# A change to a kernel

A Trainium2 kernel in raw Bass. Each change is traced through the code before it is run; then its result is given, and at the end why.

## The inputs

From the reference program:

~~~python
D_MODEL = 1024
BATCH = 1
SEQ = 256
DEPTH = 2
N_EVEN = (DEPTH + 1) // 2
N_ODD = DEPTH // 2
RMS_EPS = 1e-6
SSM_GROUP = 16
SSM_GROUPS = D_MODEL // SSM_GROUP
SSM_STATE = 64
SSM_CHUNK = 128
DT_MIN = 1e-3
DT_MAX = 1e-1
MLA_HEADS = 16
MLA_NOPE = 64
MLA_ROPE = 32
MLA_V = 64
MLA_QK = MLA_NOPE + MLA_ROPE
MLA_Q_RANK = 384
MLA_KV_RANK = 256
ROPE_THETA = 10000.0
Q_BLOCK = 128
FFN_DIM = 2816
N_EXPERTS = 8
TOP_K = 2
EXPERT_DIM = 1792
kernel_name = 'hybrid_s5_mla_moe_sandwich_adaln'
~~~

The reference program's inputs, by name, type and shape:

~~~text
x: float32 [1, 256, 1024]
c: float32 [1, 1024]
positions: int32 [1, 256]
norm_g: float32 [2, 4, 1024]
w_ada: float32 [2, 1024, 6144]
b_ada: float32 [2, 6144]
ssm_a_re: float32 [1, 64, 64]
ssm_a_im: float32 [1, 64, 64]
ssm_log_dt: float32 [1, 64]
ssm_b_re: float32 [1, 64, 64, 16]
ssm_b_im: float32 [1, 64, 64, 16]
ssm_c_re: float32 [1, 64, 16, 64]
ssm_c_im: float32 [1, 64, 16, 64]
ssm_d: float32 [1, 1024]
ssm_w_glu: float32 [1, 1024, 2048]
ffn_w_in: float32 [1, 1024, 5632]
ffn_w_out: float32 [1, 2816, 1024]
mla_w_in: float32 [1, 1024, 672]
mla_q_norm: float32 [1, 384]
mla_kv_norm: float32 [1, 256]
mla_w_uq: float32 [1, 384, 1536]
mla_w_ukv: float32 [1, 256, 2048]
mla_w_o: float32 [1, 1024, 1024]
moe_w_router: float32 [1, 1024, 8]
moe_b_router: float32 [1, 8]
moe_w_in: float32 [1, 8, 1024, 3584]
moe_w_out: float32 [1, 8, 1792, 1024]
~~~

## The kernel

This version passes the check below. Parts that the changes do not touch are left out, as marked.

~~~python
import math
from contextlib import ExitStack
import numpy as np
import concourse.bass as bass
from concourse import mybir
F32, F32R, I32, U32 = mybir.dt.float32, mybir.dt.float32r, mybir.dt.int32, mybir.dt.uint32
ALU, ACT, AX = mybir.AluOpType, mybir.ActivationFunctionType, mybir.AxisListType
P = 128
D = 1024
DT = D // P
SEQ = 256
TT = SEQ // P
EPS = 1e-6
NG, GH, NS, L = 64, 16, 64, 8
NJ = SEQ // L
GI = NG // 2
Y_ORDER = (0, 1, 4, 5, 2, 3, 6, 7)
FFN, NE, ED, FB = 2816, 8, 1792, 256
# ... lines 19 to 21 left out
QR, KR = 384, 256
PROJ = QR + KR + ROPE
HALF = ROPE // 2
SCALE = QK ** -0.5
NEG = -1e30
RING = 6
# ... lines 28 to 38 left out
def raw_stream():
# ... lines 40 to 42 left out
    ada = list(range(24, 48))
# ... lines 44 to 57 left out
V_MOE = V_MLA + 12
V_ALL = V_MOE + 3 * MSTEPS * NE
RAW_OF_ADA = {n: r for r, (k, n) in enumerate(STREAM) if k == "ada"}
RAW_OF_W = {n: r for r, (k, n) in enumerate(STREAM) if k == "w"}
# ... lines 62 to 72 left out
def program(nc, x_in, c_in, pos_in, norm_g, w_ada, b_ada, a_re, a_im, log_dt, b_re, b_im, c_re, c_im, d_in,
# ... lines 74 to 76 left out
    with ctx:
        KB = 1024
        BASE = 16512
        def at(name, shape, kb, dtype=F32):
            return nc.alloc_sbuf_tensor_at(name, shape, dtype, offset=BASE + int(kb * KB))
# ... lines 82 to 90 left out
        M = at("s5_chunk_map", [P, NG, P], 64)
        S = at("s5_state", [P, 2, GI, NJ], 104)
        O = at("s5_out_map", [P, 2, GI, L + 1, GH], 112)
        TAB = at("s5_phase", [P, 2, GI, NJ], 148)
        XN0 = at("xn0", [P, TT, D], 156)
        U = at("s5_u", [P, NG, NJ], 156)
        RTMP = at("s5_rtmp", [P, 2, 512], 164)
        R8T = at("s5_r8", [P, GI, NJ], 168)
        TMP = at("s5_tmp", [P, GI, NJ], 172)
        STRIPS = [at("s5_strip_a", [P, 2, 4, P], 180), at("s5_strip_b", [P, 2, 4, P], 176)]
        RBLKS = [at("s5_rblk_a", [P, 2, 4, L, GH], 180), at("s5_rblk_b", [P, 2, 4, L, GH], 143)]
# ... lines 102 to 109 stand in the diff
        PW = at("a_pow", [P, 2, GI, L + 1], 176)
        PWR = at("a_pow_rev", [P, 2, GI, L], 132.5)
        SM = at("s5_small", [P, 36, GI], 134.5)
        ROWS = at("param_rows", [96, P], 139)
        AROWS = at("a_rows", [96, 2, NS], 139.5)
# ... lines 115 to 118 left out
        AH = at("act_hi", [P, DT, SEQ], 160, F32R)
        AL = at("act_lo", [P, DT, SEQ], 168, F32R)
        H32 = at("act_f32", [P, DT, SEQ], 176)
# ... lines 122 to 131 left out
        MROW = at("mod_rows", [4, 2, 256], 198)
# ... lines 133 to 172 left out
        IDENT = at("ident", [P, P], kc)
        VEC = at("vec_t", [P, 88], kc + .5)
        MOD = at("mod_t", [P, NSEC, DT], kc + .875)
        CS = at("rope_cs", [P, 2, TT, HALF], kc + 1.25)
        ST = at("stats", [P, 32], kc + 1.5)
# ... lines 178 to 182 left out
        PS = ctx.enter_context(nc.psum_tensor("ps", [P, 8, 512], F32))
# ... lines 184 to 195 left out
        EPSC = at("eps_c", [P, 1], kc + 3.125 + .1875)
        WSL = at("slot_w", [P, 1], kc + 3.125 + .28125)
# ... lines 198 to 201 left out
        raw_in = [sem(f"raw_in{i}") for i in range(RING)]
# ... lines 203 to 205 left out
        def sems(text):
            return [sem(n) for n in text.split()]
        ada_used, hi_done, lo_done, unit_used = sems("ada_used hi_done lo_done unit_used")
        at_ok, ident_ok, iota_ok, rows_in, a_in, bn_in, cn_in, x_ld, pos_ld = sems(
            "at_ok ident_ok iota_ok rows_in a_in bn_in cn_in x_ld pos_ld")
        vec_ps, vec_ok, ldt_ok, at_ps, ct_ps, ct_ok, cact_ok, cb_ok = sems(
# ... lines 212 to 224 stand in the diff
        x_out, p_sb, p_rt, p_nrm, p_ps, p_f32, p_hi, p_lo = sems(
            "x_out p_sb p_rt p_nrm p_ps p_f32 p_hi p_lo")
        cs_arg, cs_ok, q_sb, q_rope, k_rope, kf_ok, vv_ok = sems(
            "cs_arg cs_ok q_sb q_rope k_rope kf_ok vv_ok")
        qk_ps, qk_sb, s_mm, s_max, e_ok, pn_ok, pt_ps, pt_sb, o_mm, o_hi, o_lo = sems(
            "qk_ps qk_sb s_mm s_max e_ok pn_ok pt_ps pt_sb o_mm o_hi o_lo")
        rc_in, tri_ok, lgt_mm, lgt_sb, lg_ps, td_ok, te_ok, msk_ok, pos_ps, hot_ok, ovf_ok = sems(
            "rc_in tri_ok lgt_mm lgt_sb lg_ps td_ok te_ok msk_ok pos_ps hot_ok ovf_ok")
        g_mm, g_f32, g_hi, g_lo, e_silu, e_prod, t_ps, t_hi, t_lo, pt1_ps, pt1_sb, ysb_ok, sc_mm, acc_ok = sems(
            "g_mm g_f32 g_hi g_lo e_silu e_prod t_ps t_hi t_lo pt1_ps pt1_sb ysb_ok sc_mm acc_ok")
        v_in = [sem(f"v_in{i}") for i in range(2)]
        v_used, v_hot, v_gps, v_x, v_gu, v_silu, v_prod, v_tps, v_t, v_y, v_sc, v_acc = sems(
# ... lines 237 to 255 left out
        def wait_raw(eng, r):
            eng.wait_ge(raw_in[r % RING], RAW_COUNT[r])
        def step_piece(kind, s, w_in2, w_out2):
            if kind == "C":
                return "p (k n) -> p k n", dict(k=2), w_out2[s * FB:(s + 1) * FB, :].rearrange("(k p) n -> p k n", p=P)
            half = "AB".index(kind)
            src = w_in2.rearrange("(k p) (g n) -> p k g n", p=P, g=2)
# ... lines 263 to 299 left out
        def wait_raw_moe(eng, i, m):
# ... lines 301 to 304 left out
            eng.wait_ge(raw_in[r % RING], i * grows + (RAW_COUNT[r] - grows))
# ... lines 306 to 310 left out
        def map_slot(g):
            return g // GI * 16 + g // 16 % 2 * GI + g % 16
        def m_blocks(eng, part, rows):
            eng.wait_ge(m_zero, 1)
            eng.wait_ge(strip_ok, 2 * part + 2)
            for i in rows:
                for c4 in range(4):
                    p0 = 32 * c4 + GH * (c4 % 2)
                    eng.dma_start(M[GH * i:GH * (i + 1), 32 * part + c4:32 * part + 32:4, GH * i:P],
                                  STRIPS[part][p0:p0 + GH, :, :, 0:(L - i) * GH].rearrange("p x b n -> p (x b) n")).then_inc(m_in[part], 16)
        @block.sync
        def _(sp):
            r0 = 0
            for src in (norm_g.rearrange("l i (t p) -> (l i t) p", p=P), d_in.rearrange("(t p) -> t p", p=P),
# ... lines 325 to 327 left out
                sp.dma_start(ROWS[r0:r0 + n, :], src).then_inc(rows_in, 16)
                r0 += n
            sp.dma_start(XN0[:, :, :], x_in[0].rearrange("(t p) n -> p t n", p=P)).then_inc(x_ld, 16)
            def load(slot, n):
                form, dims, src = unit_source(n)
                dst = RAW[:, slot, 0:unit_width(n)]
                dst = dst.rearrange(form, **dims) if dims else dst
                for g in range(dims.get("g", 1)):
                    part = (dst[:, :, g, :], src[:, :, g, :]) if "g" in dims else (dst, src)
                    sp.dma_start(*part).then_inc(raw_in[slot], 16)
            looped = 6 * MSTEPS - 1
            for r, (kind, n) in enumerate(STREAM[:RAW_OF_W[V_MOE + looped]]):
# ... lines 340 to 347 stand in the diff
                    src = w_ada[s // 6, 2 * kk * P:2 * (kk + 1) * P, (s % 6) * D:(s % 6 + 1) * D]
                    sp.dma_start(RAW[:, slot, :].rearrange("p (k n) -> p k n", k=2),
                                 src.rearrange("(k p) n -> p k n", p=P)).then_inc(raw_in[slot], 16)
                else:
                    load(slot, n)
            with sp.Fori(1, NE // 2) as i:
                for m in range(-1, looped):
                    sp.wait_ge(lo_done, moe_at(i, m - RING + 1))
                    slot = (RAW_OF_W[V_MOE] + m) % RING
                    tau, q = divmod(m + 1, 3)
                    j, s = divmod(tau - q // 2, MSTEPS)
                    if q < 2:
                        src = moe_in[bass.ds(i * 2 + j, 1), :, :].rearrange("o (k p) (g n) -> p (o k) g n", p=P, g=2)
                        dst = RAW[:, slot, :].rearrange("p (k g n) -> p k g n", k=4, g=2)
                        for g in range(2):
                            sp.dma_start(dst[:, :, g, :], src[:, 4 * q:4 * q + 4, g, s * FB:(s + 1) * FB])\
                                .then_inc(raw_in[slot], 16)
                    else:
                        src = moe_out[bass.ds(i * 2 + j, 1), s * FB:(s + 1) * FB, :].rearrange("o (k p) n -> p (o k) n", p=P)
                        sp.dma_start(RAW[:, slot, :].rearrange("p (k n) -> p k n", k=2), src).then_inc(raw_in[slot], 16)
            sp.wait_ge(lo_done, V_ALL - RING)
            load(RAW_OF_W[V_ALL - 1] % RING, V_ALL - 1)
            def pass_weights(e, k):
                w_e = moe_in[bass.ds(e, 1), :, :].rearrange("o (k p) (g n) -> p (o k) g n", p=P, g=2)
                wo_e = moe_out[bass.ds(e, 1), :, :].rearrange("o (s k p) n -> s p (o k) n", k=2, p=P)
                for s in range(MSTEPS):
                    if s == 0:
                        sp.wait_ge(v_hot, k * 3 + 1)
                    elif s >= 2:
                        sp.wait_ge(v_used, k * MSTEPS + s - 1)
# ... lines 378 to 380 left out
                    sp.dma_start(VDN[:, s % 2, :, :], wo_e[s, :, :, :]).then_inc(v_in[s % 2], 16)
            most = most_crowded(sp)
            sp.wait_ge(lo_done, V_ALL)
# ... lines 384 to 390 left out
        def _(pool):
            chain = [0]
            def link_(ins):
                link(pool, pch, chain, ins)
            link_(pool.memset(IDENT[:, :], 0.0))
            pool.affine_select(out=IDENT[:, :], in_=IDENT[:, :], compare_op=ALU.not_equal, fill=1.0, base=0,
                               pattern=[[-1, P]], channel_multiplier=1).then_inc(ident_ok, 1)
            for g2 in range(2):
# ... lines 399 to 411 stand in the diff
            pool.tensor_copy(IOTA[:, :], IOTI[:, :])
            for i in range(HALF):
                pool.memset(INVF[:, i:i + 1], float(np.float32(10000.0) ** np.float32(-i / HALF)))
            pool.memset(EPSC[:, :], EPS).then_inc(iota_ok, 1)
            def section_rows(s):
                if s >= 2:
                    wait_section_free(pool, s - 2)
                l, kind = divmod(s, 6)
                pool.dma_start(BROW[:, s % 2, :], b_ada[l, kind * D:(kind + 1) * D].rearrange("(c n) -> c n", c=4))\
                    .then_inc(bias_in[s % 2], 16)
                pool.dma_start(NROW[:, s % 2, :], norm_g[l, 1 if kind == 2 else 3, :].rearrange("(c n) -> c n", c=4))\
                    .then_inc(bias_in[s % 2], 16)
            def gate_store(s):
                pool.wait_ge(mrow_ok, s + 1)
                pool.dma_start(scr_gate[GATES.index(s), :].rearrange("(c n) -> c n", c=4), MROW[:, s % 2, :])\
                    .then_inc(gate_out[GATES.index(s)], 16)
# ... lines 428 to 435 stand in the diff
            pool.wait_ge(yt_ok, DT)
            pool.wait_ge(gate_out[0], 16)
            pool.dma_start(GROW[:, :], scr_gate[0, :].partition_broadcast(P)).then_inc(gate_in, 16)
            section_rows(6)
            pool.wait_ge(res_ok, TT)
            pool.wait_ge(gate_out[1], 16)
            pool.dma_start(GROW[:, :], scr_gate[1, :].partition_broadcast(P)).then_inc(gate_in, 16)
            for s in range(7, NSEC):
                section_rows(s)
# ... lines 445 to 462 left out
        def _(pe):
            mm, tr = nc.tensor.matmul, nc.tensor.transpose
# ... lines 465 to 475 left out
            tr(PS[:, 2, 0:85], ROWS[0:85, :], IDENT[0:85, 0:85]).then_inc(vec_ps, 1)
            pe.wait_ge(a_in, 48)
            pe.wait_ge(ldt_ok, 1)
            tr(PS[:, 3, 0:96], AROWS[:, :, :].rearrange("a g p -> a (g p)"), IDENT[0:96, 0:96]).then_inc(at_ps, 1)
            def c_rows():
                pe.wait_ge(cn_in, 64)
                for c in range(2):
                    for k in range(4):
                        last = tr(PS[:, c, k * P:(k + 1) * P], CN[:, c, k, :, :].rearrange("a x p -> a (x p)"), IDENT[:, :])
                    last.then_inc(ct_ps, 1)
            def ada_bank(s):
                return 4 + s % 2 if s < 6 else 6 + s % 2
            def ada(n):
                s, kk = divmod(n, 4)
                wait_raw(pe, RAW_OF_ADA[n])
                if n == 0:
                    pe.wait_ge(cb_ok, 1)
                if kk == 0 and s >= 2 and s not in (6, 7):
                    old = s - 2
                    pe.wait_ge(wide_ok, old + 1)
                    if old not in GATES:
                        pe.wait_ge(mod_ok, sum(1 for i in range(old + 1) if i not in GATES))
                for k in range(2):
                    for c4 in range(4):
                        last = mm(PS[32 * c4:32 * c4 + 32, ada_bank(s), 0:256], CB[:, 2 * kk + k, :],
                                  RAW[:, RAW_OF_ADA[n] % RING, k * D + c4 * 256:k * D + (c4 + 1) * 256],
                                  start=kk == 0 and k == 0, stop=kk == 3 and k == 1)
                last.then_inc(ada_used, 1)
# ... lines 504 to 509 left out
            def r_round(r):
                for c in range(2):
                    n = 2 * r + c
                    pe.wait_ge(rblk_ok, n + 1)
                    if n >= 2:
                        pe.wait_ge(rt_ok, n - 1)
                    for q in range(4):
                        last = tr(PS[:, 6 + c, q * P:(q + 1) * P],
                                  RBLKS[r % 2][:, c, q, :, :].rearrange("p t h -> p (t h)"), IDENT[:, :])
                    last.then_inc(rt_ps, 1)
# ... lines 520 to 529 left out
            def norm_0():
                pe.wait_ge(n_tok, TT)
                pe.wait_ge(ct_ok, 2)
                for dt in range(DT):
                    for tt in range(TT):
                        last = tr(PS[:, dt // 2, (dt % 2) * SEQ + tt * P:(dt % 2) * SEQ + (tt + 1) * P],
                                  XN0[:, tt, dt * P:(dt + 1) * P], IDENT[:, :])
                    if dt % 2:
# ... lines 538 to 543 stand in the diff
                            for c4 in range(4):
                                last = mm(PS[32 * c4:32 * c4 + 32, r, a * SEQ:(a + 1) * SEQ].rearrange("p (d j) -> p d j", d=DT),
                                          SHIFT[32 * r:32 * r + 32, a, GH - GH * b:3 * GH - GH * b],
                                          UT[32 * r:32 * r + 32, :, 2 * c4 + b, :], start=b == 0, stop=b == 1)
                last.then_inc(u_ps, 1)
            def state_inputs(hf):
                for gi in range(16 * hf, 16 * hf + 16):
# ... lines 551 to 554 left out
                last.then_inc(v_ps, 1)
            def strips(part):
                pe.wait_ge(o_ok, (4, 9)[part])
                if part:
                    pe.wait_ge(strip_ok, 2)
                for gq in range(4):
                    for c in range(2):
                        for g2 in range(2):
                            for c4 in range(4):
                                gi = 16 * part + 4 * gq + c4
                                half = slice(g2 * NS, (g2 + 1) * NS)
                                last = mm(PS[32 * c4:32 * c4 + 32, 6 + g2, gq * P:(gq + 1) * P],
                                          BB[half, c, gi - gi % 2:gi - gi % 2 + 2, :].rearrange("p g h -> p (g h)"),
                                          O[half, c, gi, 0:L, :].rearrange("p t h -> p (t h)"), start=c == 0, stop=c == 1)
# ... lines 569 to 578 stand in the diff
                           M[96:P, 0:16, 0:32], start=True, stop=False)
                pe.wait_ge(m_in[hf], 16 * 32)
                dts = (2 * hf, 2 * hf + 1)
                for dt in dts:
                    for a in range(2):
# ... lines 584 to 590 stand in the diff
                    for a in range(2):
                        for c in range(2):
                            for g2 in range(2):
                                for c4 in range(4):
# ... lines 595 to 643 stand in the diff
                    pe.wait_ge(glu_ok, TT * (n - 1))
                for half in range(2):
                    v = V_GLU + 2 * n + half
                    wait_unit(v)
                    w = unit(v, "p (k n) -> p k n", k=4)
                    for tt in range(TT):
                        for k in range(4):
                            kt = 4 * half + k
                            if n == 0 and tt == 0:
                                pe.wait_ge(zl_ok, Y_ORDER.index(kt) + 1)
# ... lines 654 to 700 left out
            cols = ((0, QR), (QR, PROJ))
# ... lines 702 to 751 left out
            def head_scores(h):
# ... lines 753 to 757 left out
                mm(PS[:, 2 + b, P:3 * P], QKT[:, b, 0, P:], QKT[:, b, 1, :], start=True, stop=True).then_inc(s_mm, 1)
# ... lines 759 to 766 left out
            def head_values(h):
# ... lines 768 to 773 left out
                mm(dst[:, P:], VV[:, 1, h, :], PTB[:, b, SEQ:], start=False, stop=True).then_inc(o_mm, 1)
# ... lines 775 to 812 left out
            mm(PS[:, 4, 2 * NE:3 * NE], ONES[:, :], MSK[:, 1, :], start=False, stop=True).then_inc(pos_ps, 1)
# ... lines 814 to 872 left out
            def expert_pair(i, first, last_pair):
                for tau in range(2 * MSTEPS):
# ... lines 875 to 880 left out
                    for half, m in enumerate((a, b)):
                        pe.wait_ge(lo_done, moe_at(i, m) + 1)
                        if s == 0:
                            pe.wait_ge(g_lo, e * 2 + half + 1)
# ... lines 885 to 943 left out
        def _(act):
            chain = [0]
            def link_(ins):
                link(act, ach, chain, ins)
            af, cp = nc.scalar.activation, ACT.Copy
            done = [0]
            def split_to(v_end):
                while done[0] < v_end:
                    v = done[0]
                    slot, w = v % RING, unit_width(v)
                    wait_raw(act, RAW_OF_W[v])
                    if v >= RING:
                        act.wait_ge(unit_used, v - RING + 1)
                    af(HI[:, slot, 0:w], RAW[:, RAW_OF_W[v] % RING, 0:w], cp).then_inc(hi_done, 1)
# ... lines 958 to 962 left out
            for c, cc in enumerate((c_re, c_im)):
                for x in range(2):
                    act.dma_start(CN[:, c, :, x, :], cc[x * GI:(x + 1) * GI, :, :]
                                  .rearrange("(k g) h p -> (g h) k p", k=4)).then_inc(cn_in, 16)
            act.wait_ge(at_ok, 1)
            af(SM[:, 0, :], AT[:, 64:96], ACT.Exp).then_inc(dt_ok, 1)
            act.wait_ge(tre_ok, 1)
            af(SM[:, 18, :], SM[:, 1, :], ACT.Exp)
            af(SM[:, 19, :], SM[:, 1, :], ACT.Tanh, scale=0.5)
            af(SM[:, 20, :], SM[:, 1, :], ACT.Exp, scale=float(L)).then_inc(fun_ok, 1)
            act.wait_ge(vec_ok, 1)
# ... lines 974 to 979 stand in the diff
                        act.wait_ge(res_ok, (m - 1) * TT + tt + 1)
                    last = af(junk[:, tt, :], src[:, tt, :], ACT.Square, accum_out=ST[:, tt:tt + 1])
                last.then_inc(n_ss, 1)
                act.wait_ge(n_ss, m + 1)
                af(ST[:, 6:8], ST[:, 0:2], ACT.Sqrt, bias=EPSC[:, :], scale=1.0 / D).then_inc(n_rt, 1)
# ... lines 985 to 987 left out
            def wide(s):
                act.wait_ge(ada_used, 4 * (s + 1))
                if s >= 2:
                    act.wait_ge(row_in[s % 2], 16 * (s // 2))
                af(WIDE[:, s % 2, :], PS[:, (4 if s < 6 else 6) + s % 2, 0:256], cp).then_inc(wide_ok, 1)
                act.wait_ge(wide_ok, s + 1)
                if s >= 2:
                    wait_section_free(act, s - 2)
                act.dma_start(MROW[:, s % 2, :], WIDE[0:P:32, s % 2, :]).then_inc(row_in[s % 2], 16)
            def rt_copy(n):
                act.wait_ge(rt_ps, n + 1)
                af(RTC[n % 2][:, 4 * (n // 2):4 * (n // 2) + 4, :].rearrange("p g s -> p (g s)"), PS[:, 6 + n % 2, :], cp)\
                    .then_inc(rt_ok, 1)
            def norm_hi(m):
                for dt in range(DT):
                    act.wait_ge(n_f32, DT * m + dt + 1)
                    af(AH[:, dt, :], H32[:, dt, :], cp).then_inc(n_hi, 1)
            def strip_copies(part):
# ... lines 1006 to 1023 stand in the diff
                    for c in range(2):
                        act.wait_ge(ct_ps, c + 1)
                        af(CT[:, c, :, :].rearrange("p g h -> p (g h)"), PS[:, c, :], cp).then_inc(ct_ok, 1)
                if n == 5:
                    wide(0)
                if n == 9:
                    wide(1)
                if n == 11:
                    act.wait_ge(u_ps, 1)
                    for r in range(4):
                        af(U[:, :, :].rearrange("p (d g) j -> p g d j", g=8)[:, 2 * r:2 * r + 2, :, :],
# ... lines 1035 to 1053 stand in the diff
            for n in range(4):
                for tt in range(TT):
                    act.wait_ge(*((glu_mm, n + 1) if tt == 0 else (unit_used, 2 * n + 2)))
                    if n >= 2:
                        act.wait_ge(glu_ok, TT * (n - 1))
# ... lines 1059 to 1063 left out
            def residual_stats(n, pieces):
# ... lines 1065 to 1068 left out
                af(ST[:, 16:18], ST[:, 14:16], ACT.Sqrt, bias=EPSC[:, :], scale=1.0 / D).then_inc(r_rt, 1)
# ... lines 1070 to 1075 left out
            for t in range(FSTEPS):
                va = V_FFN + 3 * t - (1 if t else 0)
                for ft in range(2):
# ... lines 1079 to 1089 left out
                    af(GTH[:, f % 4, :], FP[:, f % 4, :], cp).then_inc(f_hi, 1)
# ... lines 1091 to 1102 left out
            af(CS[:, 0, :, :], ROT[:, 3, :, :], ACT.Sin).then_inc(cs_ok, 1)
# ... lines 1104 to 1113 left out
            af(ST[:, 6:8], ST[:, 2:4], ACT.Sqrt, bias=EPSC[:, :], scale=1.0 / KR).then_inc(p_rt, 1)
            for i in range(5):
                act.wait_ge(p_f32, i + 1)
                af(CQH[:, i, :], C32[:, i, :], cp).then_inc(p_hi, 1)
# ... lines 1118 to 1128 left out
            for b in range(4):
                kv = PS[:, (6 + b) % 8, :].rearrange("p (h d) -> p h d", h=4)
                af(KF[:, 0, 4 * b:4 * b + 4, 0:NOPE], kv[:, :, 0:NOPE], cp).then_inc(kf_ok, 1)
                af(VV[:, 0, 4 * b:4 * b + 4, :], kv[:, :, NOPE:], cp).then_inc(vv_ok, 1)
            split_to(V_MLA + 12)
            for i in range(H + 3):
                if i < H:
# ... lines 1136 to 1138 left out
                    af(QKT[:, i % 2, :, :].rearrange("p a s -> p (a s)"), PS[0:QK, i % 2, :], cp).then_inc(qk_sb, 1)
# ... lines 1140 to 1149 left out
                if 0 <= h < H:
# ... lines 1151 to 1153 left out
                    af(PTB[:, h % 2, :], PS[:, 4 + h % 2, 0:384], cp).then_inc(pt_sb, 1)
                h = i - 3
                if h >= 0 and h % 2:
                    act.wait_ge(o_mm, h + 1)
                    af(OTH[:, h // 2, :], PS[:, 6 + (h // 2) % 2, 0:SEQ], cp).then_inc(o_hi, 1)
# ... lines 1159 to 1165 left out
            af(LGT[:, :], PS[0:NE, 4, 0:SEQ], cp).then_inc(lgt_sb, 1)
            act.wait_ge(td_ok, 1)
            af(WT[:, 1, :], WT[:, 0, :], ACT.Exp).then_inc(te_ok, 1)
            def gather_columns(e, b, r, first=False):
# ... lines 1170 to 1172 left out
                for q in range(4):
                    scale, shift = MOD[:, 10, 4 * r + q:4 * r + q + 1], MOD[:, 9, 4 * r + q:4 * r + q + 1]
# ... lines 1175 to 1177 left out
                af(XEH[:, b, 4 * r:4 * r + 4, :].rearrange("p a s -> p (a s)"),
                   XE32[:, 4 * r:4 * r + 4, :].rearrange("p a s -> p (a s)"), cp).then_inc(g_hi, 1)
            def weighted_rows(e, b, first, last_expert):
# ... lines 1181 to 1185 left out
                af(YSB[:, :], PS[:, 2 * b:2 * b + 2, :].rearrange("p a n -> p (a n)"), cp,
                   scale=WSL[:, 0:1]).then_inc(ysb_ok, 1)
            def slot_rows(e, first):
# ... lines 1189 to 1192 left out
                af(WSL[:, 0:1], PS[:, 7, SEQ:SEQ + 1], cp).then_inc(pt1_sb, 1)
            def split_moe(i, m):
                wait_raw_moe(act, i, m)
                act.wait_ge(unit_used, moe_at(i, m) - RING + 1)
                af(HI[:, (V_MOE + m) % RING, :], RAW[:, (RAW_OF_W[V_MOE] + m) % RING, :], cp).then_inc(hi_done, 1)
            def products_hi(i, tau, first):
# ... lines 1199 to 1202 left out
                af(EGH[:, tau % 2, :, :].rearrange("p a s -> p (a s)"), PS[:, 6, 0:2 * P], cp).then_inc(t_hi, 1)
# ... lines 1204 to 1234 left out
            def second_pass(e, k):
# ... lines 1236 to 1239 left out
                af(VY[:, :], PS[:, 0:2, :].rearrange("p a n -> p (a n)"), cp).then_inc(v_y, 1)
# ... lines 1241 to 1254 left out
        def _(dve):
            chain = [0]
            v_ = nc.vector
            def link_(ins):
                link(dve, dch, chain, ins)
            tt_, ts_, stt = v_.tensor_tensor, v_.tensor_scalar, v_.scalar_tensor_tensor
            done = [0]
            def split_to(v_end):
                while done[0] < v_end:
                    v = done[0]
                    slot, w = v % RING, unit_width(v)
# ... lines 1266 to 1277 left out
            def reduce_angle(r, x, k, quarter):
                link_(ts_(k, x, INV_2PI, quarter, ALU.mult, ALU.add))
                link_(ts_(k, k, ROUND, None, ALU.add))
                link_(ts_(k, k, -ROUND, None, ALU.add))
                link_(stt(out=r, in0=k, scalar=-TWO_PI_1, in1=x, op0=ALU.mult, op1=ALU.add))
                link_(stt(out=r, in0=k, scalar=-TWO_PI_2, in1=r, op0=ALU.mult, op1=ALU.add))
                link_(stt(out=r, in0=k, scalar=-TWO_PI_3, in1=r, op0=ALU.mult, op1=ALU.add))
                if quarter:
                    link_(ts_(r, r, math.pi / 2, None, ALU.add))
                return ts_(r, r, PI_SAFE, -PI_SAFE, ALU.min, ALU.max)
            def sm(i, n=1):
                return SM[:, i, :] if n == 1 else SM[:, i:i + n, :]
            dve.wait_ge(a_in, 48)
            v_.tensor_copy(AROWS[64:96, :, :], LDT[64:96, :].unsqueeze(2).broadcast_to([32, 2, NS])).then_inc(ldt_ok, 1)
            dve.wait_ge(vec_ps, 1)
            v_.tensor_copy(VEC[:, 0:85], PS[:, 2, 0:85]).then_inc(vec_ok, 1)
            dve.wait_ge(at_ps, 1)
            v_.tensor_copy(AT[:, :], PS[:, 3, 0:96]).then_inc(at_ok, 1)
            dve.wait_ge(at_ok, 1)
            are, aim = AT[:, 0:32], AT[:, 32:64]
            tt_(sm(24), are, are, ALU.mult)
            link_(tt_(sm(25), aim, aim, ALU.mult))
            link_(tt_(sm(24), sm(24), sm(25), ALU.add))
            v_.reciprocal(sm(24), sm(24))
            dve.wait_ge(dt_ok, 1)
            tt_(sm(1), are, sm(0), ALU.mult).then_inc(tre_ok, 1)
            link_(tt_(sm(2), aim, sm(0), ALU.mult))
            for i, f in enumerate((1.0, 0.5, float(L), 1.0, float(L))):
                last = ts_(sm(8 + i), sm(2), f, None, ALU.mult)
# ... lines 1307 to 1312 stand in the diff
            ar, ai = PW[:, 0, :, 1], PW[:, 1, :, 1]
            v_.memset(PW[:, 0, :, 0], 1.0)
            v_.memset(PW[:, 1, :, 0], 0.0)
            tt_(ar, sm(18), sm(16), ALU.mult)
            tt_(ai, sm(18), sm(13), ALU.mult)
            link_(ts_(sm(25), sm(18), 1.0, None, ALU.add))
            tt_(sm(25), sm(19), sm(25), ALU.mult)
            link_(tt_(sm(26), sm(14), sm(14), ALU.mult))
            link_(tt_(sm(25), sm(25), sm(16), ALU.mult))
# ... lines 1322 to 1344 left out
            cmul([BB[:, c, :, :] for c in range(2)], fb, [BN[:, c, :, :] for c in range(2)], tb).then_inc(bb_ok, 1)
            dve.wait_ge(bb_ok, 1)
            def r_block(r):
# ... lines 1348 to 1361 left out
                tt_(o[0], o[0], t[0], ALU.subtract).then_inc(rblk_ok, 1)
                tt_(o[1], o[1], t[1], ALU.add).then_inc(rblk_ok, 1)
            def mod_rows(s):
                dve.wait_ge(row_in[s % 2], 16 * (s // 2 + 1))
                dve.wait_ge(bias_in[s % 2], 32 * (s // 2 + 1))
                rows = MROW[:, s % 2, :]
                if s in GATES:
                    link_(tt_(rows, rows, BROW[:, s % 2, :], ALU.add))
                    tt_(rows, rows, NROW[:, s % 2, :], ALU.mult).then_inc(mrow_ok, 1)
                else:
                    tt_(rows, rows, BROW[:, s % 2, :], ALU.add).then_inc(mrow_ok, 1)
            def mod_columns(s):
# ... lines 1374 to 1376 left out
                src = PS[:, bank, 256:256 + DT]
                l, kind = divmod(s, 6)
                if kind in (1, 4):
                    w = VEC[:, (4 * l + (0 if kind == 1 else 2)) * DT:(4 * l + (0 if kind == 1 else 2) + 1) * DT]
                    stt(out=MOD[:, s, :], in0=src, scalar=1.0, in1=w, op0=ALU.add, op1=ALU.mult).then_inc(mod_ok, 1)
                else:
                    v_.tensor_copy(MOD[:, s, :], src).then_inc(mod_ok, 1)
            def norm_rows(m, src, dst):
                dve.wait_ge(n_rt, m + 1)
                link_(v_.reciprocal(ST[:, 8:10], ST[:, 6:8]))
                for tt in range(TT):
                    ts_(dst[:, tt, :], src[:, tt, :], ST[:, 8 + tt:9 + tt], None, ALU.mult).then_inc(n_tok, 1)
# ... lines 1389 to 1403 left out
            def norm_lo(m, dt):
                dve.wait_ge(n_hi, DT * (m - 1) + dt + 1)
                tt_(AL[:, dt, :], H32[:, dt, :], AH[:, dt, :].bitcast(F32), ALU.subtract).then_inc(n_lo, 1)
            def o_part(q):
# ... lines 1408 to 1414 left out
                t0, t1 = [RTMP[:, c, :].rearrange("p (g t h) -> p g t h", g=sh[1], t=sh[2]) for c in range(2)]
# ... lines 1416 to 1430 left out
            for dt in range(DT):
                dve.wait_ge(n_ps, dt // 2 + 1)
                a, b = columns(0, dt)
                src = PS[:, dt // 2, (dt % 2) * SEQ:(dt % 2 + 1) * SEQ].rearrange("p (j t) -> p t j", t=L)
                ts_(UT[:, dt, :, :], src, a, b, ALU.mult, ALU.add).then_inc(n_f32, 1)
            for r in range(6, 8):
                r_block(r)
# ... lines 1438 to 1458 stand in the diff
            dve.wait_ge(ct_ok, 2)
            dve.wait_ge(rt_ps, 16)
# ... lines 1461 to 1471 stand in the diff
            for hf in range(2):
                g = slice(16 * hf, 16 * hf + 16)
                cos, sin, t, r8 = TAB[:, 0, g, :], TAB[:, 1, g, :], TMP[:, g, :], R8T[:, g, :]
                vr, vi = [PS[:, 2 * c + hf, :].rearrange("p (g j) -> p g j", j=NJ) for c in range(2)]
                gr, gim = [G[:, c, g, :] for c in range(2)]
# ... lines 1477 to 1480 left out
                tt_(t, vr, sin, ALU.mult).then_inc(s_ok, 1)
                dve.wait_ge(s_ok, 2 * hf + 1)
# ... lines 1483 to 1487 left out
                g0, g1 = [a[:, :, 0:NJ - 1] for a in (gr, gim)]
                cos, sin, t = [a[:, :, 0:NJ - 1] for a in (cos, sin, t)]
                tt_(sr, g0, cos, ALU.mult)
                link_(tt_(t, g1, sin, ALU.mult))
                tt_(si, g1, cos, ALU.mult)
                link_(tt_(sr, sr, t, ALU.subtract))
# ... lines 1494 to 1516 stand in the diff
            split_to(6)
            for n in range(4):
                for tt in range(TT):
                    dve.wait_ge(sig_ok, 2 * n + tt + 1)
                    tt_(TOK[:, tt, n * FB:(n + 1) * FB], PS[:, 2 * (n % 2) + tt, 0:FB], SG[:, n % 2, tt, :], ALU.mult)\
# ... lines 1522 to 1524 left out
            def residual(n, pieces):
                dve.wait_ge(r_ss, n + 1)
                tt_(ST[:, 14:16], ST[:, 10:14:2], ST[:, 11:14:2], ALU.add).then_inc(r_sum, 1)
# ... lines 1528 to 1543 left out
            for t in range(FSTEPS):
                va = V_FFN + 3 * t - (1 if t else 0)
                for ft in range(2):
# ... lines 1547 to 1555 left out
                    tt_(GTL[:, f % 4, :], FP[:, f % 4, :], GTH[:, f % 4, :].bitcast(F32), ALU.subtract).then_inc(f_lo, 1)
# ... lines 1557 to 1574 left out
            reduce_angle(ROT[:, 3, :, :], ROT[:, 0, :, :], ROT[:, 1, :, :], 0.25).then_inc(cs_arg, 1)
            dve.wait_ge(p_rt, 1)
            link_(v_.reciprocal(ST[:, 8:12], ST[:, 4:8]))
            for tt in range(TT):
                q, kv = PR[:, tt, 0:QR], PR[:, tt, QR:QR + KR]
                ts_(q, q, ST[:, 8 + tt:9 + tt], None, ALU.mult)
                ts_(kv, kv, ST[:, 10 + tt:11 + tt], None, ALU.mult).then_inc(p_nrm, 1)
# ... lines 1582 to 1585 left out
            for i in range(5):
                dve.wait_ge(p_hi, i + 1)
                tt_(CQL[:, i, :], C32[:, i, :], CQH[:, i, :].bitcast(F32), ALU.subtract).then_inc(p_lo, 1)
# ... lines 1589 to 1602 left out
            for tt in range(TT):
                kr = PR[:, tt, QR + KR:].unsqueeze(1)
                link_(rotate(kr, kr, tt, 1))
                v_.tensor_copy(KF[:, tt, :, NOPE:], kr.broadcast_to([P, H, ROPE])).then_inc(k_rope, 2)
# ... lines 1607 to 1616 left out
            for b in range(4):
                kv = PS[:, 2 + b, :].rearrange("p (h d) -> p h d", h=4)
                v_.tensor_copy(KF[:, 1, 4 * b:4 * b + 4, 0:NOPE], kv[:, :, 0:NOPE]).then_inc(kf_ok, 1)
                v_.tensor_copy(VV[:, 1, 4 * b:4 * b + 4, :], kv[:, :, NOPE:]).then_inc(vv_ok, 1)
# ... lines 1621 to 1623 left out
            for i in range(H + 3):
                h = i - 2
                if 0 <= h < H:
# ... lines 1627 to 1630 left out
                    ts_(PB[:, b, P:], PB[:, b, P:], ST[:, 17 + 2 * b:18 + 2 * b], None, ALU.mult).then_inc(pn_ok, 1)
                h = i - 1
                if 0 <= h < H:
# ... lines 1634 to 1637 left out
                    for tt in range(TT):
                        c0, c1 = (0, P) if tt == 0 else (P, 3 * P)
                        last = v_.tensor_tensor_reduce(
                            out=PB[:, b, c0:c1], in0=PS[:, 2 + b, c0:c1], in1=MASK[:, P if tt == 0 else 0:],
                            scale=1.0, scalar=3 * NEG, op0=ALU.add, op1=ALU.max, accum_out=ST[:, 12 + 2 * b + tt:13 + 2 * b + tt])
                    link_(last)
                    ts_(ST[:, 4 + 2 * b:6 + 2 * b], ST[:, 12 + 2 * b:14 + 2 * b], -SCALE, None, ALU.mult).then_inc(s_max, 1)
# ... lines 1645 to 1678 left out
            tt_(WT[:, 0, :], M8[:, :, 1], M8[:, :, 0], ALU.subtract).then_inc(td_ok, 1)
# ... lines 1680 to 1687 left out
            tt_(MSK[:, :, :], SEL[:, 0, :, :], SEL[:, 1, :, :], ALU.add).then_inc(msk_ok, 1)
# ... lines 1689 to 1711 left out
            def split_moe(i, m):
                slot = (V_MOE + m) % RING
# ... lines 1714 to 1809 left out
~~~

## The check

Each version is built for the chip and then run in the instruction-level simulator with its race detector on. The run must end, and the outputs must be finite and agree with the reference within bounds. A version can fail by a data race, a semaphore race, a deadlock, NaN or inf, wrong values, a read of memory that it has not written, or a refusal by the build. The simulator fills memory that was never written with NaN and refuses most reads of bytes that still belong to an earlier tile. The race detector takes semaphore waits and drains, with what follows from them, as order. Queue order serves between TensorE's matmuls and transposes, except in the row-tile case below; on another engine it does not order a compute instruction's write after an earlier compute instruction's read, whatever the distance. It also counts as data races, when nothing orders them, two engines on one PSUM bank and 32-partition quadrant, reads included; two matmuls from different row tiles of one tiling mode into one bank and quadrant; and two Pool instructions in which different Q7 cores both read or both write the same 16 partitions, the cores being counted from each operand's start partition. A wait on an engine's compute instruction covers its earlier compute instructions. Most reads of SBUF or PSUM bytes last written under another tensor's name are refused, padding included.

## Change 1, to the kernel above

~~~diff
--- before.py
+++ after.py
@@ -102,8 +102,9 @@
         BB = at("s5_bb", [P, 2, GI, GH], 184)
         UT = at("u_t", [P, DT, L, NJ], 188)
         SHIFT = at("s5_shift", [P, 2, 3 * GH], 179)
-        Y1 = [at("s5_y1_a", [P, 2, 2, L, 2, GH], 164), at("s5_y1_b", [P, 2, 2, L, 2, GH], 184)]
-        YT = at("y_t", [P, DT, L, NJ], 152)
+        TURN = at("s5_turns", [P, 3, 8, GI], 112)
+        YR = at("s5_y", [P, DT, L, NJ], 148)
+        YT = at("y_t", [P, DT, SEQ], 156)
         BN = at("b_nat", [P, 2, GI, GH], 116)
         CN = at("c_nat", [P, 2, 4, 2, NS], 120)
         CT = at("c_t", [P, 2, GI, GH], 172)
@@ -212,13 +213,13 @@
             "vec_ps vec_ok ldt_ok at_ps ct_ps ct_ok cact_ok cb_ok")
         wide_ok, mrow_ok, mod_ps, mod_ok, gate_in, mask_ok = sems("wide_ok mrow_ok mod_ps mod_ok gate_in mask_ok")
         dch, ach, pch = sems("dve_chain act_chain pool_chain")
-        dt_ok, tre_ok, ang_ok, fun_ok, bb_ok = sems("dt_ok tre_ok ang_ok fun_ok bb_ok")
+        dt_ok, tre_ok, ang_ok, fun_ok, bb_ok, shift_ok = sems("dt_ok tre_ok ang_ok fun_ok bb_ok shift_ok")
         rblk_ok, rt_ps, rt_ok, o_ok, strip_ps, strip_ok, m_zero, tab_ok = sems(
             "rblk_ok rt_ps rt_ok o_ok strip_ps strip_ok m_zero tab_ok")
         m_in = [sem(f"m_in{i}") for i in range(2)]
         n_ss, n_rt, n_tok, n_ps, n_f32, n_hi, n_lo = sems("n_ss n_rt n_tok n_ps n_f32 n_hi n_lo")
-        u_ps, u_ok, v_ps, s_ok, y_ps, y1_ok, yt_ps, yt_ok, zh_ok, zl_ok = sems(
-            "u_ps u_ok v_ps s_ok y_ps y1_ok yt_ps yt_ok zh_ok zl_ok")
+        u_ps, u_ok, v_ps, s_ok, y_ps, yr_ok, yt_ok, zh_ok, zl_ok = sems(
+            "u_ps u_ok v_ps s_ok y_ps yr_ok yt_ok zh_ok zl_ok")
         glu_mm, sig_ok, glu_ok = sems("glu_mm sig_ok glu_ok")
         r_ss, r_sum, r_rt, res_ok = sems("r_ss r_sum r_rt res_ok")
         f_mm, f_silu, f_prod, f_hi, f_lo = sems("f_mm f_silu f_prod f_hi f_lo")
@@ -340,8 +341,8 @@
                 if r >= RING:
                     k0, n0 = STREAM[r - RING]
                     sp.wait_ge(ada_used if k0 == "ada" else lo_done, n0 + 1)
-                if r in (RING + 16, RING + 20):
-                    m_blocks(sp, (r - RING - 16) // 4, range(0, L, 2))
+                if r in (RING + 15, RING + 18):
+                    m_blocks(sp, (r - RING - 15) // 3, range(0, L, 2))
                 slot = r % RING
                 if kind == "ada":
                     s, kk = divmod(n, 4)
@@ -399,13 +400,11 @@
                 for c, b in enumerate((b_re, b_im)):
                     pool.dma_start(BN[g2 * NS:(g2 + 1) * NS, c, :, :],
                                    b[g2 * GI:(g2 + 1) * GI, :, :].rearrange("g p h -> p g h")).then_inc(bn_in, 16)
-            for half in range(2):
-                pool.memset(M[:, half * GI:(half + 1) * GI, :], 0.0)
             link_(pool.memset(SHIFT[:, :, :], 0.0))
             blocks = IDENT[:, :].rearrange("p (r a h) -> p r a h", r=4, a=2)
             link_(pool.tensor_tensor(SHIFT[:, :, GH:2 * GH], blocks[:, 0, :, :], blocks[:, 1, :, :], ALU.add))
             link_(pool.tensor_tensor(SHIFT[:, :, GH:2 * GH], SHIFT[:, :, GH:2 * GH], blocks[:, 2, :, :], ALU.add))
-            pool.tensor_tensor(SHIFT[:, :, GH:2 * GH], SHIFT[:, :, GH:2 * GH], blocks[:, 3, :, :], ALU.add).then_inc(m_zero, 1)
+            pool.tensor_tensor(SHIFT[:, :, GH:2 * GH], SHIFT[:, :, GH:2 * GH], blocks[:, 3, :, :], ALU.add).then_inc(shift_ok, 1)
             pool.dma_start(POSI[:, :], pos_in[0, :].rearrange("(t p) -> p t", p=P),
                            allow_slow_non_contiguous=True).then_inc(pos_ld, 16)
             link_(pool.iota(IOTI[:, :], pattern=[[1, P]], base=0, channel_multiplier=0))
@@ -428,8 +427,8 @@
             section_rows(0)
             section_rows(1)
             section_rows(2)
+            section_rows(3)
             gate_store(2)
-            section_rows(3)
             section_rows(4)
             section_rows(5)
             gate_store(5)
@@ -538,6 +537,7 @@
                         last.then_inc(n_ps, 1)
             def shuffle_inputs():
                 pe.wait_ge(n_f32, DT)
+                pe.wait_ge(shift_ok, 1)
                 for a in range(2):
                     for b in range(2):
                         for r in range(4):
@@ -569,10 +569,12 @@
                 last.then_inc(strip_ps, 1)
             def y_tile(g):
                 dt, gg = divmod(g, 8)
-                c4, slot = gg // 2, 2 * (dt % 2) + gg % 2
-                return PS[32 * c4:32 * c4 + 32, dt // 2, slot * P:(slot + 1) * P]
+                c4 = gg // 2
+                cols = PS[32 * c4:32 * c4 + 32, dt // 2, dt % 2 * SEQ:(dt % 2 + 1) * SEQ]
+                return cols.rearrange("p (t a h) -> p a t h", t=L, a=2)[:, gg % 2, :, :]
             def outputs(hf):
                 pe.wait_ge(s_ok, 2 * hf + 1)
+                pe.wait_ge(m_zero, 1)
                 for q in (hf, hf + 2):
                     for c4 in range(4):
                         mm(PS[32 * c4:32 * c4 + 32, q, :].rearrange("p (a n) -> p a n", a=16), M[96:P, 0, 0:32],
@@ -584,7 +586,8 @@
                         for g2 in range(2):
                             for c4 in range(4):
                                 g = 8 * (dt + 4 * g2) + 2 * c4 + a
-                                last = mm(y_tile(g), U[:, g, :], M[:, map_slot(g), :], start=False, stop=False)
+                                last = mm(y_tile(g), U[:, g, :], M[:, map_slot(g), :].rearrange("p (t h) -> p t h", t=L),
+                                          start=False, stop=False)
                 last.then_inc(y_ps, 1)
                 pe.wait_ge(s_ok, 2 * hf + 2)
                 for dt in dts:
@@ -595,49 +598,49 @@
                                     gi = 8 * dt + 2 * c4 + a
                                     half = slice(g2 * NS, (g2 + 1) * NS)
                                     last = mm(y_tile(g2 * GI + gi), S[half, c, gi, :],
-                                              O[half, c, gi, 1:L + 1, :].rearrange("p t h -> p (t h)"),
+                                              O[half, c, gi, 1:L + 1, :],
                                               start=False, stop=c == 1 and dt % 2 == 1 and a == 1)
                 last.then_inc(y_ps, 1)
-            def turn_outputs(hf):
-                for k, q in enumerate((hf, hf + 2)):
-                    pe.wait_ge(y1_ok, 4 * hf + 2 * k + 2)
-                    for d in range(2):
-                        for t in range(L):
-                            for c4 in range(4):
-                                rows = slice(32 * c4, 32 * c4 + 32)
-                                last = mm(PS[rows, q, (8 * d + t) * NJ:(8 * d + t + 1) * NJ],
-                                          Y1[hf][rows, k, d, t, :, :].rearrange("p a h -> p (a h)"), IDENT[rows, rows], start=True, stop=True)
-                    last.then_inc(yt_ps, 1)
-            for r in range(4):
-                r_round(r)
-                ada(2 * r)
-                ada(2 * r + 1)
-                if r == 0:
-                    c_rows()
-                if r == 1:
-                    norm_0()
+            r_round(0)
+            ada(0)
+            ada(1)
+            c_rows()
+            r_round(1)
+            ada(2)
+            ada(3)
+            norm_0()
+            r_round(2)
+            ada(4)
+            ada(5)
+            r_round(3)
+            ada(6)
+            ada(7)
             r_round(4)
             r_round(5)
             mod_columns(0)
             mod_columns(1)
             shuffle_inputs()
+            ada(8)
+            ada(9)
             r_round(6)
+            ada(10)
+            ada(11)
             r_round(7)
             pe.wait_ge(rt_ok, 16)
             pe.wait_ge(u_ok, 4)
             state_inputs(0)
             state_inputs(1)
-            for n in range(8, 20):
+            for n in range(12, 16):
                 ada(n)
             strips(0)
             mod_columns(3)
+            for n in range(16, 20):
+                ada(n)
+            strips(1)
             for n in range(20, 24):
                 ada(n)
-            strips(1)
             outputs(0)
-            turn_outputs(0)
             outputs(1)
-            turn_outputs(1)
             mod_columns(4)
             for n in range(4):
                 if n >= 2:
@@ -974,6 +977,8 @@
             af(ST[:, 24:32], VEC[:, 72:80], ACT.Silu).then_inc(cact_ok, 1)
             act.wait_ge(ang_ok, 1)
             af(SM[:, 13:18, :], SM[:, 3:8, :], ACT.Sin).then_inc(fun_ok, 1)
+            act.wait_ge(ang_ok, 2)
+            af(TURN[:, 0, :, :], TURN[:, 1, :, :], ACT.Sin).then_inc(fun_ok, 1)
             def norm_stats(m, src, junk):
                 for tt in range(TT):
                     if m:
@@ -1006,18 +1011,14 @@
                 act.wait_ge(strip_ps, part + 1)
                 for g2 in range(2):
                     af(STRIPS[part][:, g2, :, :].rearrange("p a n -> p (a n)"), PS[:, 6 + g2, :], cp).then_inc(strip_ok, 1)
-            def y_copies(hf):
-                act.wait_ge(y_ps, 2 * hf + 2)
-                for k, q in enumerate((hf, hf + 2)):
-                    for d in range(2):
-                        af(Y1[hf][:, k, d, :, :, :].rearrange("p t a h -> p a t h"),
-                           PS[:, q, d * SEQ:(d + 1) * SEQ].rearrange("p (a t h) -> p a t h", a=2, t=L), cp).then_inc(y1_ok, 1)
-            def gelus(hf):
-                for n in range(4 * hf, 4 * hf + 4):
-                    dt = Y_ORDER[n]
-                    act.wait_ge(yt_ok, n + 1)
-                    link_(af(H32[:, dt, :].rearrange("p (j t) -> p t j", t=L), YT[:, dt, :, :], ACT.Gelu_apprx_tanh))
-                    af(AH[:, dt, :], H32[:, dt, :], cp).then_inc(zh_ok, 1)
+            def gelus(n):
+                dt = Y_ORDER[2 * n]
+                act.wait_ge(yt_ok, 2 * n + 2)
+                link_(af(H32[:, dt:dt + 2, :], YT[:, dt:dt + 2, :], ACT.Gelu_apprx_tanh))
+                af(AH[:, dt:dt + 2, :], H32[:, dt:dt + 2, :], cp).then_inc(zh_ok, 1)
+            for g in range(0, NG, 16):
+                last = af(M[:, g:g + 16, :], IDENT[:, :].unsqueeze(1).broadcast_to([P, 16, P]), cp, scale=0.0)
+            last.then_inc(m_zero, 1)
             for n in range(16):
                 rt_copy(n)
                 if n == 1:
@@ -1035,19 +1036,17 @@
                            PS[:, r, :].rearrange("p (a d j) -> p a d j", a=2, d=DT), cp).then_inc(u_ok, 1)
             wide(2)
             wide(3)
-            wide(4)
             strip_copies(0)
             m_blocks(act, 0, range(1, L, 2))
+            wide(4)
             strip_copies(1)
             m_blocks(act, 1, range(1, L, 2))
             wide(5)
             act.wait_ge(v_ps, 2)
             split_to(1)
-            y_copies(0)
-            gelu_ahead = af(ST[:, 20:21], EPSC[:, :], ACT.Gelu_apprx_tanh)
-            y_copies(1)
-            gelus(0)
-            gelus(1)
+            af(ST[:, 20:21], EPSC[:, :], ACT.Gelu_apprx_tanh)
+            for n in range(4):
+                gelus(n)
             split_to(2)
             act.dma_start(X[:, :, :], x_in[0].rearrange("(t p) n -> p t n", p=P)).then_inc(x_ld, 16)
             split_to(6)
@@ -1307,6 +1306,11 @@
             link_(last)
             link_(reduce_angle(sm(3, 3), sm(8, 3), sm(26, 3), 0.0))
             reduce_angle(sm(6, 2), sm(11, 2), sm(26, 2), 0.25).then_inc(ang_ok, 1)
+            for k in range(4):
+                last = ts_(TURN[:, 0, k, :], sm(2), float(2 * L << k), None, ALU.mult)
+            link_(last)
+            link_(reduce_angle(TURN[:, 1, 0:4, :], TURN[:, 0, 0:4, :], TURN[:, 2, 0:4, :], 0.0))
+            reduce_angle(TURN[:, 1, 4:8, :], TURN[:, 0, 0:4, :], TURN[:, 2, 0:4, :], 0.25).then_inc(ang_ok, 1)
             dve.wait_ge(cact_ok, 1)
             v_.tensor_copy(CB[:, :, :], ST[:, 24:32].unsqueeze(2).broadcast_to([P, DT, 32])).then_inc(cb_ok, 1)
             dve.wait_ge(fun_ok, 2)
@@ -1438,21 +1442,12 @@
             dve.wait_ge(rblk_ok, 16)
             v_.memset(TAB[:, 0, :, 0:1], 1.0)
             link_(v_.memset(TAB[:, 1, :, 0:1], 0.0))
-            z = [sm(17), sm(15)]
-            nz = [sm(33), sm(34)]
-            m = 1
-            while m < NJ:
+            dve.wait_ge(fun_ok, 3)
+            for k in range(5):
+                m = 1 << k
+                z = [TURN[:, 0, 3 + k, :], TURN[:, 0, k - 1, :]] if k else [sm(17), sm(15)]
                 y = [a.unsqueeze(2).broadcast_to([P, GI, m]) for a in z]
                 link_(cmul([TAB[:, c, :, m:2 * m] for c in range(2)], [TAB[:, c, :, 0:m] for c in range(2)], y, tmp(m)))
-                if 2 * m < NJ:
-                    t1, t2 = sm(27), sm(28)
-                    tt_(t1, z[0], z[0], ALU.mult)
-                    tt_(t2, z[1], z[1], ALU.mult)
-                    link_(tt_(nz[1], z[0], z[1], ALU.mult))
-                    tt_(nz[0], t1, t2, ALU.subtract)
-                    link_(ts_(nz[1], nz[1], 2.0, None, ALU.mult))
-                    z, nz = nz, z
-                m *= 2
             v_.memset(R8T[:, :, 0:1], 0.0)
             v_.tensor_copy(R8T[:, :, 1:], sm(20).unsqueeze(2).broadcast_to([P, GI, NJ - 1])).then_inc(tab_ok, 1)
             dve.wait_ge(tab_ok, 1)
@@ -1461,11 +1456,11 @@
             for n, q in enumerate([*range(GI // 4), None]):
                 o_part(q).then_inc(o_ok, 1)
                 dve.wait_ge(o_ok, n + 1)
-                if n == 3:
+                if n == 4:
                     mod_rows(2)
                     mod_rows(3)
+                if n == 5:
                     mod_columns(3)
-            mod_rows(4)
             flat = lambda a: a.rearrange("p g j -> p (g j)")
             dve.wait_ge(v_ps, 2)
             link_(v_.memset(S[:, :, :, 0:1], 0.0))
@@ -1494,23 +1489,26 @@
                 link_(tt_(t, g0, sin, ALU.mult))
                 tt_(si, si, t, ALU.add).then_inc(s_ok, 1)
             def skip_term(hf):
-                for n in range(4 * hf, 4 * hf + 4):
-                    dt = Y_ORDER[n]
-                    dve.wait_ge(yt_ps, n // 2 + 1)
-                    stt(out=YT[:, dt, :, :], in0=UT[:, dt, :, :], scalar=VEC[:, 64 + dt:65 + dt],
-                        in1=PS[:, dt // 2, (dt % 2) * SEQ:(dt % 2 + 1) * SEQ].rearrange("p (t j) -> p t j", t=L),
-                        op0=ALU.mult, op1=ALU.add).then_inc(yt_ok, 1)
-            def z_lo(hf):
-                for n in range(4 * hf, 4 * hf + 4):
-                    dt = Y_ORDER[n]
-                    dve.wait_ge(zh_ok, n + 1)
-                    tt_(AL[:, dt, :], H32[:, dt, :], AH[:, dt, :].bitcast(F32), ALU.subtract).then_inc(zl_ok, 1)
+                for k, q in enumerate((hf, hf + 2)):
+                    src = PS[:, q, :]
+                    v_.transpose(YR[:, 2 * q:2 * q + 2, :, :].rearrange("p d t j -> p (d t j)"), src).then_inc(yr_ok, 1)
+                for k, q in enumerate((hf, hf + 2)):
+                    dve.wait_ge(yr_ok, 2 * hf + k + 1)
+                    for dt in (2 * q, 2 * q + 1):
+                        stt(out=YT[:, dt, :].rearrange("p (j t) -> p t j", t=L), in0=UT[:, dt, :, :], scalar=VEC[:, 64 + dt:65 + dt],
+                            in1=YR[:, dt, :, :], op0=ALU.mult, op1=ALU.add).then_inc(yt_ok, 1)
+            def z_lo(n):
+                dt = Y_ORDER[2 * n]
+                dve.wait_ge(zh_ok, n + 1)
+                tt_(AL[:, dt:dt + 2, :], H32[:, dt:dt + 2, :], AH[:, dt:dt + 2, :].bitcast(F32), ALU.subtract).then_inc(zl_ok, 2)
             dve.wait_ge(y_ps, 3)
             skip_term(0)
             split_to(1)
+            mod_rows(4)
+            dve.wait_ge(y_ps, 4)
             skip_term(1)
-            z_lo(0)
-            z_lo(1)
+            for n in range(4):
+                z_lo(n)
             split_to(2)
             mod_columns(4)
             mod_rows(5)
~~~

### Trace

1. Hunks in order.
 - Buffers: Y1 goes. TURN at 112, YR at 148 and YT moved from 152 to 156 arrive.
 - Semaphores: shift_ok and yr_ok are new; y1_ok and yt_ps go.
 - SP: m_blocks at r = 21 and 24 (were 22 and 26).
 - Pool: M memsets removed; shift_ok on SHIFT; section_rows(3) before gate_store(2).
 - PE: shuffle_inputs waits shift_ok; y_tile columns become (t a h); outputs waits m_zero; turn_outputs removed; ada and r_round reordered.
 - ACT: Sin into TURN, M zeroed by scaled copies, gelus over pairs of dt, y_copies gone, wide(4) later.
 - DVE: TURN angles, TAB doubling from TURN, mod_rows moved, skip_term with a 32×32 transpose, paired z_lo.

2. TURN is 3·8·32·4 = 3072 bytes, 112 to 115. O takes 36 KiB from 112; BN starts at 116, CN at 120. Can `o_part` overwrite turns still in use? DVE reads TURN in the TAB loop, then increments `tab_ok` and executes `dve.wait_ge(tab_ok, 1)` before o_part. ACT's Sin is covered by `dve.wait_ge(fun_ok, 3)`. Closed.

3. Turn values: index k holds 2L·2^k times the angle; indices 4 to 7 are the quarter-shifted ones. The loop takes, for k = 1, cosine TURN[0, 4] and sine TURN[0, 0], angle 16; m = 2 needs 2·8 = 16. For k = 4: indices 7 and 3, angle 128 = 16·8. k = 0 uses sm(17), sm(15). Correct. ACT overwrites TURN[0] after `ang_ok` 2, which follows the DVE reads.

4. M zeroing: each `af(M[:, g:g + 16, :], IDENT..., scale=0.0)` writes finite zeros, since IDENT is finite. ACT follows at_ok, which follows the PE transpose through IDENT. g = 0, 16, 32, 48 covers all 64 slots. `last.then_inc(m_zero, 1)` covers the earlier three, and m_blocks waits m_zero. SHIFT is now ordered by `pe.wait_ge(shift_ok, 1)`. Closed.

5. Order of ada and strips. strips(0) needs o_ok 4; the DVE at n = 4 needs row_in for sections 2 and 3, thus ada 8 to 15, all issued before strips(0). ACT's wide(2) and wide(3) also precede strip_copies(0). mod_columns(3) on PE follows strips(0); DVE meets it at n = 5. strips(1) waits o_ok 9, which DVE reaches after that. ada(20) needs section 3's mod_ok, given at n = 5. SP at r = 21 waits strip_ok 2, with raws 0 to 20 already issued; the exact STREAM order is left out. No cycle appears in the printed lines.

6. PSUM layout: column = 256(dt%2) + 32t + 16a + h, rows 32·c4 + j. The 32×32 block transpose on DVE gives partition 32·c4 + 16a + h and column (d t j). That is the YR shape, and each YR slice is 512 columns. The Trainium skill (the VectorE page) describes DVE transpose as independent 32×32 blocks, which is what is needed. PSUM is a legal DVE input. Banks read in skip_term(0) are 0 and 2, while PE's outputs(1) uses 1 and 3. Closed.

7. YR is 8·8·32·4 = 8 KiB, 148 to 156, the bytes of TAB. Can skip_term(0) overwrite TAB while half 1 uses it? q = 0 writes 148 to 150 and q = 2 writes 152 to 154: these are TAB[0, 0:16] and TAB[1, 0:16], half 0. Those reads end by s_ok 2, before y_ps 3. skip_term(1) writes 150 to 152 and 154 to 156 after y_ps 4, which follows s_ok 4. Closed.

8. YT is 8·256·4 = 8 KiB, so 156 to 164; U has the same range. YT[dt] covers U groups 8dt to 8dt+7. skip_term(0) writes dt 0, 1, 4, 5, the groups of outputs(0), done by y_ps 2. skip_term(1) writes 2, 3, 6, 7 after y_ps 4. The state inputs ended at v_ps 2. Closed against U.

9. Other tensors in 156 to 164: `AH = at("act_hi", [P, DT, SEQ], 160, F32R)` takes 160 to 168, 1 KiB per dt. AH[dt] therefore lies on YT[dt + 4] for dt 0 to 3. Does anything keep the AH writes behind the uses of YT[4:8]? With the old YT at 152 to 160 there was no overlap.
 - DVE, skip_term(0), k = 0: writes YT[0], YT[1], yt_ok = 1, 2.
 - DVE, k = 1, q = 2: waits yr_ok 2, writes YT[4] at 160 to 161 and YT[5] at 161 to 162, yt_ok = 3, 4.
 - ACT, gelus(0): dt = 0, `act.wait_ge(yt_ok, 2)`, Gelu into H32[0:2], then `af(AH[:, dt:dt + 2, :], ...)` writes 160 to 162.
 ACT holds only yt_ok 2 at that write. The YT[4] and YT[5] writes signal 3 and 4. DVE waits on nothing from ACT between them. Two engines write 160 to 162 with no order.

10. Could another wait supply the order? `link_` on ACT orders only ACT's own chain. The preceding split_to(1) and Gelu preload read nothing from skip_term. DVE first waits on ACT's zh_ok in z_lo, after both skip_terms. So nothing closes it.

11. Next trip: gelus(1), dt = 4, waits yt_ok 4 and reads YT[4:6], bytes AH[0:2] may already have replaced. Even on a favourable schedule that read takes foreign or wrong data. Middle trip: gelus(2), dt = 2, waits yt_ok 6 and writes AH[2:4] over YT[6:8], whose writes signal 7 and 8; same fault. Last trip: gelus(3), dt = 6, writes AH[6:8] at 166 to 168, clear of YT.

12. H32 at 176 to 184 covers the strips; their DMA reads end before y_ps 3 through m_in waits. AL at 168 to 176 covers R8T and TMP, last used before skip_term. z_lo adds 2 to zl_ok, and PE waits Y_ORDER.index(kt) + 1, so each pair releases properly. Closed.

13. Weighing: the clash of AH[0:2] with YT[4:6] is unordered on every schedule, and the conflicting write in gelus(0) comes before the read in gelus(1). The expected first report is a data race between ACT's AH copy and DVE's YT write. The foreign-name read and wrong values stand behind it.

Verdict before the run: it fails with a data race (chance of passing: 3 in 100).

### Result

The version read memory that it had not written, or went out of bounds.

~~~text
RuntimeError: Attempt to read data for sbuf tensor y_t_73 (id: 30) accessed memory that's potentially conflicting with
  - act_hi_86 (line 81, 
~~~

## Trying a fix

Steps 9 and 11 found it: `y_t_73` is YT at 156 and `act_hi_86` is AH at 160. AH[0:2] lies on YT[4:6] and AH[2:4] on YT[6:8], but `gelus` copies into AH first. Each half must finish both Gelu reads before either copy.

~~~diff
--- before.py
+++ after.py
@@ -1012,9 +1012,12 @@
                 for g2 in range(2):
                     af(STRIPS[part][:, g2, :, :].rearrange("p a n -> p (a n)"), PS[:, 6 + g2, :], cp).then_inc(strip_ok, 1)
-            def gelus(n):
-                dt = Y_ORDER[2 * n]
-                act.wait_ge(yt_ok, 2 * n + 2)
-                link_(af(H32[:, dt:dt + 2, :], YT[:, dt:dt + 2, :], ACT.Gelu_apprx_tanh))
-                af(AH[:, dt:dt + 2, :], H32[:, dt:dt + 2, :], cp).then_inc(zh_ok, 1)
+            def gelus(hf):
+                dts = (Y_ORDER[4 * hf], Y_ORDER[4 * hf + 2])
+                for k, dt in enumerate(dts):
+                    act.wait_ge(yt_ok, 4 * hf + 2 * k + 2)
+                    last = af(H32[:, dt:dt + 2, :], YT[:, dt:dt + 2, :], ACT.Gelu_apprx_tanh)
+                link_(last)
+                for dt in dts:
+                    af(AH[:, dt:dt + 2, :], H32[:, dt:dt + 2, :], cp).then_inc(zh_ok, 1)
             for g in range(0, NG, 16):
                 last = af(M[:, g:g + 16, :], IDENT[:, :].unsqueeze(1).broadcast_to([P, 16, P]), cp, scale=0.0)
@@ -1046,6 +1049,6 @@
             split_to(1)
             af(ST[:, 20:21], EPSC[:, :], ACT.Gelu_apprx_tanh)
-            for n in range(4):
-                gelus(n)
+            for hf in range(2):
+                gelus(hf)
             split_to(2)
             act.dma_start(X[:, :, :], x_in[0].rearrange("(t p) n -> p t n", p=P)).then_inc(x_ld, 16)
~~~

Each half now waits for its last `yt_ok` and links its second Gelu before writing AH. AH[0:2] covers only YT[4:6], already read; AH[2:4] covers only YT[6:8], likewise read. `zh_ok` still counts pairs 0, 4, 2, 6, as `z_lo` expects, and `z_lo` is not awaited by these Gelus, so no cycle arises. No space is added. The remaining risk is a later fault in the reordered schedule or under left-out buffers. Chance of passing: 84 in 100.

The patched version passed the check.

The passing check confirms that with both Gelus of a half before its `AH` copies, the bytes shared by `YT` and `AH` are used in turn; the patched version was not run on a chip. The patch cures the fault, giving up a half's first copy between its Gelus. "before either copy" says too much: only `AH[0:2]` and `AH[2:4]` lie on `YT`; `AH[4:6]` and `AH[6:8]` start at 164 or later.

## Why change 1 failed

The deciding rule is the check's: most reads of SBUF or PSUM bytes last written under another tensor's name are refused. In the passing kernel `YT` ended at 160, where `AH` begins, so the copies needed no order against it.

A chip would be harmed too (not run). If the `AH` copy lands after DVE's `YT[4:6]` writes, the Gelu input is lost. If it lands before them, those writes destroy `AH[0:2]`, which `z_lo` reads later.

The trace in hindsight. Steps 9 and 11 found the overlap and both accesses; step 13 ranked them wrongly. It said that the "expected first report is a data race" and put the foreign-name read behind it. The missing order is real: `gelus(0)` waits only for `yt_ok` 2. Yet the refused read does not need a race report first. If DVE finishes `YT[4:6]` before the copy, which is likely since it waits on nothing from ACT between them, the next ACT instruction on `YT` reads `act_hi` bytes and is refused there.

Step 11 overstated the read, "Even on a favourable schedule": had the `AH` copy come first, the `YT` read would be sound and `AH` spoiled. What it says of the write in `gelus(3)` is true, but it leaves out the read there: `YT[6:8]` lies on bytes of `AH[2:4]`, which `gelus(2)` has written.

To carry over. When a buffer's fixed offset moves, compare its new byte range with every tensor used while it is live, slice by slice in the loop's order. Where the second tensor may be written between a write of the first and its read, by whichever engine, expect the foreign-name read as well as any race.
